# A change to a kernel

A Trainium2 kernel in raw Bass. Each change is traced through the code before it is run; then its result is given, and at the end why.

## The inputs

From the reference program:

~~~python
D_MODEL = 1024
BATCH = 1
SEQ = 1024
DEPTH = 1
DEC_BATCH = 8
DEC_SEQ = 1
PAST_LEN = 1024
PAGE_SIZE = 128
MIX_W = D_MODEL
LRU_W = MIX_W // 2
LRU_BLOCKS = 8
LRU_BW = LRU_W // LRU_BLOCKS
CONV_W = 4
LRU_C = 8.0
N_HEADS = 8
HEAD_DIM = (MIX_W - LRU_W) // N_HEADS
ATT_W = N_HEADS * HEAD_DIM
N_KV_HEADS = 2
KV_GROUP = N_HEADS // N_KV_HEADS
ROT_DIM = HEAD_DIM // 4
ROPE_THETA = 500000.0
IDX_HEADS = 4
IDX_DIM = 64
TOPK_MAX = 256
Q_BLOCK = 128
D_FF = -(-8 * D_MODEL // (3 * 256)) * 256
EPS = 1e-6
IN_SIZES = (LRU_W, LRU_W, ATT_W, N_KV_HEADS * HEAD_DIM, N_KV_HEADS * HEAD_DIM,
            IDX_HEADS * IDX_DIM, IDX_DIM, IDX_HEADS)
IN_W = sum(IN_SIZES)
kernel_name = 'hymba_rglru_dsa_decode_step'
~~~

The reference program's inputs, by name, type and shape:

~~~text
x_prompt: float32 [1, 1024, 1024]
x_sample: float32 [8, 1, 1024]
cache_k: float32 [1, 80, 128, 2, 64]
cache_v: float32 [1, 80, 128, 2, 64]
cache_ik: float32 [1, 80, 128, 64]
state_h: float32 [1, 8, 512]
state_conv: float32 [1, 8, 3, 512]
page_table: int32 [8, 8]
c_prompt: float32 [1, 1024]
c_sample: float32 [8, 1024]
ada_w: float32 [1, 1024, 6144]
ada_b: float32 [1, 6144]
ln1_g: float32 [1, 1024]
w_in: float32 [1, 1024, 2116]
conv_w: float32 [1, 4, 512]
conv_b: float32 [1, 512]
lru_wa: float32 [1, 8, 64, 64]
lru_ba: float32 [1, 512]
lru_wx: float32 [1, 8, 64, 64]
lru_bx: float32 [1, 512]
lru_lambda: float32 [1, 512]
q_norm_g: float32 [1, 64]
k_norm_g: float32 [1, 64]
gn_lru_g: float32 [1, 512]
gn_att_g: float32 [1, 512]
w_out: float32 [1, 1024, 1024]
ln2_g: float32 [1, 1024]
w_gate: float32 [1, 1024, 2816]
w_up: float32 [1, 1024, 2816]
w_down: float32 [1, 2816, 1024]
~~~

## The kernel

This version passes the check below. Parts that the changes do not touch are left out, as marked.

~~~python
from contextlib import ExitStack
import numpy as np
import concourse.bass as bass
from concourse import mybir
P = 128
ALU = mybir.AluOpType
ACT = mybir.ActivationFunctionType
AX = mybir.AxisListType
F32 = mybir.dt.float32
F32R = mybir.dt.float32r
BF16 = mybir.dt.bfloat16
I32 = mybir.dt.int32
D = 1024
KD = D // P
T = 1024
# ... lines 16 to 20 left out
NTT = T // P
ALLT = NTT + 1
LRU = 512
LT = LRU // P
NH, NKV, HD = 8, 2, 64
GRP = NH // NKV
IH = 4
TOPK = 256
QK = NH * HD + NKV * HD
# ... lines 30 to 33 left out
NKEY = PG * P + 1
# ... lines 35 to 39 left out
NEG = -1.0e30
FIRST_SEL = TOPK // P
# ... lines 42 to 46 left out
CHUNKS = [(1792, IQK), (1536, 256), (1024, 256), (1280, 256)]
NQKV = 3 * ALLT
# ... lines 49 to 61 left out
SLOTS = 3
U_ALL = U_FFN + FB * UPB
S_OFF = {}
_o = 0
for _i in range(FIRST_SEL, NTT):
    S_OFF[_i] = _o
    _o += P * (_i + 1)
S_DEC = _o
S_ALL = _o + NKEY
SEL = [(i, P, P * (i + 1), S_OFF[i]) for i in range(FIRST_SEL, NTT)] + [(NTT, NB, NKEY, S_DEC)]
# ... lines 72 to 84 stand in the diff
ADA = 12
ADA_1 = 4
ADA_ORDER = (2, 3, 0, 1) + tuple(range(4, ADA))
HT = T // 2
ACT_NORM = (1, 4, 6)
NG = NTT * NKV
AHEAD = 2
NLG = (AHEAD + 1) * GRP
def tile_of(n):
    return n // NKV
# ... lines 95 to 102 left out
def norm_count(m):
    return sum(q % KD not in ACT_NORM for q in range(m + 1))
def qkv_bit(n):
    return 1 + n * 16 // 26
# ... lines 107 to 113 stand in the diff
    ctx = ExitStack()
    with ctx:
        def sb(name, shape, dt=F32):
# ... lines 117 to 120 left out
        ident = consts[:, C_ID:C_ID + P]
# ... lines 122 to 132 left out
        pt_sb = sb("pt_sb", [1, NB * PG], I32)
        lasts = sb("lasts", [P, 80])
        keyK = sb("keyK", [P, NSEL], I32)
        keyC = sb("keyC", [P, NSEL], I32)
        keyXs = [sb(f"keyX{i}", [P, NSEL], I32) for i in range(2)]
        keyX = keyXs[0]
        keyM = sb("keyM", [P, NSEL], I32)
        keep = sb("keep", [P, NSEL], I32)
        keyN = sb("keyN", [P, NSEL], I32)
        keyL = sb("keyL", [P, 2, NSEL], I32)
        negb = sb("negb", [P, 1])
        cnt = sb("cnt", [P, NSEL])
        rstd = sb("rstd", [P, ALLT, NH + NKV])
# ... lines 146 to 156 left out
        RH, RP = base, base + 2 * KD * NTOK * 4
        size = 2 * KD * NTOK * 4 + 146688 + 1024
        ctx.enter_context(nc.sbuf_tensor("arena", [P, size // 4], F32))
        def at(name, shape, off, dt=F32):
# ... lines 161 to 166 left out
        RING = RP + 60352
# ... lines 168 to 181 left out
        qk = at("qk", [P, ALLT, QK], RP)
        vt = at("vt", [P, ALLT, P], RP + 23040)
        iqk = at("iqk", [P, ALLT, IQK], RP + 27648)
        C_OFF = (RP + 39328, Q5, Q5 + 16384, Q5)
        C_LEN = (KD * IQK * 4, 8192, 8192, 8192)
        craw = [at(f"craw{j}", [P, KD, w], C_OFF[j]) for j, (_, w) in enumerate(CHUNKS)]
        cL = [at(f"cL{j}", [P, KD, w], C_OFF[j], F32R) for j, (_, w) in enumerate(CHUNKS)]
        cH = [at(f"cH{j}", [P, KD, w], C_OFF[j] + C_LEN[j], F32R) for j, (_, w) in enumerate(CHUNKS)]
        score = at("score", [P, S_ALL], RP + 39328)
        early = {i: at(f"early{i}", [P, P * (i + 1)], RP + 12288 + 1536 * (i - 2)) for i in (2, 3)}
        wraw = [at(f"wraw{i}", [P, KD, P], RING + 4096 * i) for i in range(SLOTS)]
        wH = [at(f"wH{i}", [P, KD, P], RING + 12288 + 8192 * i, F32R) for i in range(SLOTS)]
# ... lines 194 to 221 left out
        kT = at("kT", [P, NKV, 2, T], RH, F32R)
# ... lines 223 to 262 left out
        ps = ctx.enter_context(nc.psum_tensor("ps", [P, 8, 512], F32))
# ... lines 264 to 277 left out
        s_nsp = sem("softplus_ready")
# ... lines 279 to 298 left out
        s_craw = [sem(f"chunk_loaded{i}") for i in range(len(CHUNKS) - 1)]
        s_cH = sem("chunk_high")
# ... lines 301 to 303 left out
        s_pq = sem("qkv_proj_done")
        s_pqe = sem("qkv_proj_evacuated")
# ... lines 306 to 311 left out
        s_lmod = sem("late_modulation_ready")
        s_qkr = sem("qk_rotated")
# ... lines 314 to 318 left out
        s_re = sem("scores_relu")
        s_sa = sem("scores_added")
# ... lines 321 to 331 left out
        s_thr = sem("threshold_ready")
        s_sgn = sem("signs_summed")
        s_kept = sem("kept_keys_marked")
        s_sel = sem("selection_done")
        s_wr = [sem(f"unit_loaded{i}") for i in range(SLOTS)]
        s_wH = sem("unit_high")
        s_wL = sem("unit_low")
# ... lines 339 to 349 left out
        s_kl = sem("k_low")
        s_kt = sem("k_transposed")
        s_kte = sem("k_evacuated")
# ... lines 353 to 415 left out
        def _(sp):
# ... lines 417 to 423 left out
            def load_chunk(j):
                c0, w = CHUNKS[j]
                sp.dma_start(craw[j][:], in_src[:, :, c0:c0 + w]).then_inc(s_craw[j % 3], 16)
# ... lines 427 to 473 left out
            def load_unit(u, src, first=False):
                if u >= SLOTS:
                    sp.wait_ge(s_wL, u - SLOTS + 1)
                sp.dma_start(wraw[u % SLOTS][:], src).then_inc(s_wr[u % SLOTS], 16)
# ... lines 478 to 480 left out
            sp.wait_ge(s_sc, IH * (NTT - FIRST_SEL))
# ... lines 482 to 487 left out
            sp.wait_ge(s_pq, ALLT)
            load_chunk(3)
            sp.wait_ge(s_pqe, ALLT)
# ... lines 491 to 510 left out
            sp.wait_ge(s_qkr, 1)
            sp.dma_start(o["k_prompt"][0, 0].rearrange("(t p) k d -> p t (k d)", p=P),
                         qk[:, 0:NTT, NH * HD:QK]).then_inc(s_kvst, 16)
            sp.dma_start(o["k_sample"][0].rearrange("b t k d -> (b t) (k d)"),
                         qk[0:NB, NTT, NH * HD:QK]).then_inc(s_kvst, 16)
# ... lines 516 to 547 left out
            def load_ffn(u, slot, k, f0, n=0):
                sp.wait_ge(s_wL, n + (u - SLOTS + 1))
                if k < 4:
                    src = (gate_src, up_src)[k % 2][:, :, bass.ds(f0 * P + (k // 2) * P, P)]
                    sp.dma_start(wraw[slot][:], src).then_inc(s_wr[slot], 16)
                else:
                    src = a["w_down"][0][bass.ds(f0 * P + (k - 4) * P, P), :]
                    sp.dma_start(wraw[slot][:].rearrange("p k n -> p (k n)"), src).then_inc(s_wr[slot], 16)
# ... lines 556 to 577 left out
        def _(pool):
            pool.memset(wbd[:], 0.0).then_inc(s_wbd0, 1)
            def chunk_low(j):
                pool.wait_ge(s_cH, j + 1)
                pool.tensor_tensor(cL[j][:], craw[j][:], cH[j][:].bitcast(F32), ALU.subtract).then_inc(s_cL, 1)
# ... lines 583 to 601 left out
            pool.drain().then_inc(s_nsp, 1)
            pool.wait_ge(s_spill, 16)
            for i in range(NTT):
# ... lines 605 to 610 left out
                if i >= FIRST_SEL:
# ... lines 612 to 614 left out
                if i >= FIRST_SEL:
                    pool.tensor_tensor(istk[s][:, :, 1, :].bitcast(F32R), q, istk[s][:, :, 0, :], ALU.subtract)
                pool.tensor_tensor(ikstk[s][:, 1].bitcast(F32R), k, ikstk[s][:, 0], ALU.subtract)
                pool.drain().then_inc(s_il, 1)
            def low(u, n=0):
# ... lines 620 to 626 stand in the diff
                h0, h1 = PHASE_HEADS[j]
                return qk[:, :, h0 * HD:h1 * HD].rearrange("p t (h d) -> p t h d", h=h1 - h0)
            def squared(j):
                pool.wait_ge(s_pqe, ALLT * (j + 1))
                pool.tensor_tensor(sqh[j][:].rearrange("p t (h d) -> p t h d", d=HD), heads(j), heads(j),
                                   ALU.mult).then_inc(s_qsq, 1)
            def rotated(j):
# ... lines 634 to 647 left out
                pool.tensor_tensor(x1, t[0], t[1], ALU.subtract)
# ... lines 649 to 655 left out
            def conv(c):
# ... lines 657 to 671 left out
                pool.tensor_scalar(new, new, cw[3], None, ALU.mult)
                pool.drain()
                pool.tensor_tensor(new, new, acc, ALU.add)
# ... lines 675 to 680 stand in the diff
            rotated(1)
            scaled(1)
            squared(2)
# ... lines 684 to 689 left out
            pool.drain().then_inc(s_qkr, 1)
# ... lines 691 to 705 left out
            pool.wait_ge(s_wH, U_ALL)
            pool.tensor_tensor(wlast[2][:], wlast[0][:], wlast[1][:].bitcast(F32), ALU.subtract).then_inc(s_wL, 1)
        @block.scalar
        def _(act):
            A = nc.scalar.activation
            act.wait_ge(s_c, 16 * 3)
            A(c_si[:], c_in[:], ACT.Silu).then_inc(s_csi, 1)
            act.wait_ge(s_clr, 1)
            A(sqj[0:NB, :], xs_in[:], ACT.Square, accum_out=ssq[0:NB, NTT:ALLT])
            act.drain()
            for i in range(NTT):
                act.wait_ge(s_x[i], 16)
                A(sqj[:], xin[:, i, :], ACT.Square, accum_out=ssq[:, i:i + 1])
# ... lines 719 to 721 left out
            A(ssq[:], ssq[:], ACT.Sqrt).then_inc(s_rt, 1)
            act.wait_ge(s_mte, 3)
            A(sp2[:, 0, :], sp2[:, 0, :], ACT.Exp, scale=-1.0).then_inc(s_exl, 1)
            def ada_row(j, rows):
                act.wait_ge(s_adp, j + 1)
                if j >= 2:
# ... lines 728 to 736 stand in the diff
            chunk_high(0)
            ada_row(2, mrow)
            ada_row(3, mrow)
            act.wait_ge(s_gn, 1)
            act.wait_ge(s_t, 1)
            nc.scalar.copy(hH[:, :, T:NTOK], samp[:]).then_inc(s_h, 1)
            def normed_high(m):
                hf, k = m // KD, m % KD
                tok = slice(hf * HT, (hf + 1) * HT)
                if k in ACT_NORM:
                    if m >= 4:
                        act.wait_ge(s_l, m - 2)
                    A(tt[m % 4][:], xhat[:, k, tok], ACT.Identity, bias=mod[:, k, 0:1], scale=g1p[:, k, 0:1])
# ... lines 750 to 752 left out
                nc.scalar.copy(hH[:, k, tok], tt[m % 4][:]).then_inc(s_h, 1)
            def index_evac(n):
# ... lines 755 to 757 left out
                nc.scalar.copy(iqk[0:m, i, :], ps[0:m, INDEX_BANK[i], 0:IQK]).then_inc(s_pje, 1)
            def transposed_evac(i):
                act.wait_ge(s_it, i + 1)
                if i >= FIRST_SEL:
                    nc.scalar.copy(iqT[i][:], ps[:, 4, :].rearrange("p (h t) -> p h t", h=IH))
                nc.scalar.copy(ikT[:, :, i * P:(i + 1) * P],
                               ps[:, 5, 0:256].rearrange("p (r t) -> p r t", r=2))
                act.drain().then_inc(s_ite, 1)
            def page_keys(p):
                act.wait_ge(s_dit, p + 1)
                b0 = 2 if p < 2 else 4
                nc.scalar.copy(ikb[p][:], ps[:, b0:b0 + 2, :].rearrange("p b n -> p (b n)")).then_inc(s_die, 1)
            def scores_relu(i, h0=0, h1=IH):
                w = P * (i + 1)
                for h in range(h0, h1):
                    g = IH * (i - FIRST_SEL) + h
# ... lines 774 to 777 left out
                    A(relu[g % 2][:, 0:w], ps[:, b0:b1, :].rearrange("p b n -> p (b n)")[:, 0:w],
# ... lines 779 to 802 left out
            A(nkey[:], ps[0:32, 6, 0:1], ACT.Relu).then_inc(s_dnr, 1)
# ... lines 804 to 817 left out
            A(reld[:], ps[0:32, 6:8, :].rearrange("p b n -> p (b n)"), ACT.Relu).then_inc(s_dir, 1)
            def qkv_evac(n):
# ... lines 820 to 822 left out
                act.wait_ge(s_pq, n + 1)
                if j == 0:
                    nc.scalar.copy(qk[0:m, i, NH * HD:QK], src[:, 0:P])
                    nc.scalar.copy(vt[0:m, i, :], src[:, P:2 * P])
                    act.drain().then_inc(s_pqe, 1)
                else:
                    nc.scalar.copy(qk[0:m, i, 256 * (j - 1):256 * j], src).then_inc(s_pqe, 1)
            def high(u):
                s = u % SLOTS
                act.wait_ge(s_wr[s], 16 * (u // SLOTS + 1))
                if u >= SLOTS:
                    act.wait_ge(s_un, u - SLOTS + 1)
                nc.scalar.copy(wH[s][:], wraw[s][:]).then_inc(s_wH, 1)
            def signs(r):
                act.wait_ge(s_thr, r + 1)
                for n in range(SEL_ACT, NSEL):
                    i, m, w, off = SEL[n]
                    ins = A(junk[0:m, off:off + w], score[0:m, off:off + w], ACT.Sign, scale=-1.0,
                            bias=keyXs[r % 2][0:m, n:n + 1].bitcast(F32), accum_out=cnt[0:m, n:n + 1])
                act.drain().then_inc(s_sgn, 1)
            def unit_evac(u):
# ... lines 844 to 847 left out
                if u < LT:
                    nc.scalar.copy(cols(xr[:, u, 3:3 + NTOK]), wide(bank))
                else:
                    if u == LT + 2:
                        act.wait_ge(s_xc, LT)
                    A(cols(gel[:, u - LT, :]), wide(bank), ACT.Gelu_apprx_tanh)
                for q in range(4 if u >= 1 else 0):
                    g = 4 * ADA_ORDER[ADA_1 + u - 1] + q
                    A(mod[:, g, :], ps[:, bank + 2, CW + q * 9:CW + q * 9 + 9], ACT.Identity,
                      bias=vec[:, V_ADA + g:V_ADA + g + 1])
                act.drain().then_inc(s_lev, 1)
            act.wait_ge(s_sa, IH * (NTT - FIRST_SEL))
            for r in range(KEY_BITS):
                signs(r)
                for n in range(NQKV):
                    if qkv_bit(n) == r:
                        qkv_evac(n)
                for j, (h0, h1) in enumerate(PHASE_HEADS):
                    if r == PHASE_BIT[j] + 1:
                        act.wait_ge(s_qv, j + 1)
                        A(rstd[:, :, h0:h1], rstd[:, :, h0:h1], ACT.Sqrt).then_inc(s_qr, 1)
# ... lines 869 to 905 stand in the diff
                else:
                    act.wait_ge(s_bt, q_item(2 * i - 1) + 1)
                nc.scalar.copy(stk[:, :, 0, :].bitcast(F32R),
                               qk[:, i, 0:NH * HD].rearrange("p (h d) -> p h d", h=NH)).then_inc(s_qs, 1)
            def q_evac(n):
                act.wait_ge(s_bt, q_item(n) + 1)
                if n > AHEAD:
                    act.wait_ge(s_lg, GRP * (n - AHEAD))
                s = n % (AHEAD + 1)
                nc.scalar.copy(qT[:, GRP * s:GRP * (s + 1), :],
                               ps[:, 4 + q_item(n) % 2, :].rearrange("p (h t) -> p h t", h=GRP)).then_inc(s_bte, 1)
            def exponential(g):
                act.wait_ge(s_lm, g + 1)
                buf = lg[g % NLG][:, 0:P * (tile_of(g // GRP) + 1)]
                A(buf, buf, ACT.Exp, bias=nb[:, g % NLG:g % NLG + 1], scale=-1.0,
                  accum_out=psum_r[:, g % NLG:g % NLG + 1]).then_inc(s_ex, 1)
            def probs_out(n, step):
# ... lines 923 to 925 left out
                    act.wait_ge(s_pv, kb - 3)
                nc.scalar.copy(pT[kb % 4][:], ps[:, 4 + item % 2, :]).then_inc(s_bte, 1)
            q_high(0)
# ... lines 929 to 934 stand in the diff
                i, new = tile_of(n), n + AHEAD
                if new < NG:
                    q_evac(new)
                    if new % NKV == 1 and tile_of(new) + 1 < NTT:
                        q_high(tile_of(new) + 1)
                for step in range(max(GRP + 1, i + 1)):
                    if step <= i:
# ... lines 942 to 947 stand in the diff
                else:
                    A(gsq[:, n, 0:T].rearrange("p (t n) -> p t n", t=NTT), attT[:, 0:NTT, n - LT, :],
                      ACT.Square).then_inc(s_gsq, 1)
            def page_keys_out(b):
# ... lines 952 to 955 left out
                nc.scalar.copy(kbT[s][:, 0:1024], ps[:, 4:6, :].rearrange("p b n -> p (b n)")).then_inc(s_dke, 1)
                if b == 0:
                    act.wait_ge(s_dqe, 2)
                nc.scalar.copy(kbT[s][:, 1024:1025], knew[:, b:b + 1]).then_inc(s_dke, 1)
            def group_root(n):
                act.wait_ge(s_gv, n + 1)
                r = (rstd[:, :, 0:2], nr[1][:, T:NTOK])[n]
                A(r, r, ACT.Sqrt).then_inc(s_gr, 1)
            def mix_source(c, n):
                t0, w = OUT_CHUNKS[c]
                if n < LT:
                    return gel[:, n, t0:t0 + w], slice(t0, t0 + w)
                p0 = OUT_PROMPT[c]
                return attT[:, t0 // P:(t0 + p0) // P, n - LT, :], slice(t0, t0 + p0)
            def mix_high(c, n):
# ... lines 971 to 975 left out
                nc.scalar.copy(dst, src).then_inc(s_gH, 1)
            def squared(g):
# ... lines 978 to 986 left out
                A(dst, xT[:, n, t0:t0 + w], ACT.Square).then_inc(s_sq2, 1)
            def root2(c):
                t0, w = OUT_CHUNKS[c]
                act.wait_ge(s_v2, c + 1)
                A(nr2[:, t0:t0 + w], nr2[:, t0:t0 + w], ACT.Sqrt).then_inc(s_r2, 1)
            def normed2_high(c, d):
                t0, w = OUT_CHUNKS[c][0], OUT_PROMPT[c]
                act.wait_ge(s_t2, KD * c + d + 1)
                A(h2H[:, d, t0:t0 + w], n2[d % 2][:, 0:w], ACT.Identity,
                  bias=mod[:, 24 + d, 0:1]).then_inc(s_h2, 1)
# ... lines 997 to 1015 left out
            nc.scalar.copy(nr[1][:, 0:T], ps[:, 6:8, :].rearrange("p b n -> p (b n)")).then_inc(s_gr, 1)
# ... lines 1017 to 1023 left out
            A(dlg[:], dlg[:], ACT.Exp, bias=dsm[:, 1:2], scale=SCALE, accum_out=dsm[:, 2:3]).then_inc(s_dex, 1)
# ... lines 1025 to 1043 left out
            A(gss[:], attT[:, NTT, :, 0:NB], ACT.Square).then_inc(s_gsq, 1)
            squared(3)
            high(U_OUT + 7)
            for g in range(4, NU_OUT):
# ... lines 1048 to 1051 left out
                if g == KD:
                    act.wait_ge(s_gt, 3 * KD + 1)
                    nc.scalar.copy(mixH[:, LT:KD, T:NTOK], attT[:, NTT, :, 0:NB]).then_inc(s_gH, 1)
# ... lines 1055 to 1063 left out
            nc.scalar.copy(h2H[:, :, T:NTOK], samp[:]).then_inc(s_h2, 1)
            for d in range(KD):
                t0, w = OUT_CHUNKS[2][0], OUT_PROMPT[2]
                act.wait_ge(s_t2, 2 * KD + d + 2)
                A(h2H[:, d, t0:t0 + w], n2[d % 2][:, 0:w], ACT.Identity,
                  bias=mod[:, 24 + d, 0:1]).then_inc(s_h2, 1)
            def split(u, i=None):
                s = u % SLOTS
                act.wait_ge(s_wr[s], (i * 64 if i is not None else 0) + 16 * (u // SLOTS + 1))
                nc.scalar.copy(wH[s][:], wraw[s][:]).then_inc(s_wH, 1)
# ... lines 1074 to 1079 left out
            def gate_act(f, par, b, i=None):
# ... lines 1081 to 1084 left out
                A(cols(sg[:]), wide(0), ACT.Silu).then_inc(s_sg, 1)
            def product_high(f, par, b, i=None):
                n2 = i * 4 if i is not None else 0
                act.wait_ge(s_af, n2 + (2 * b + f + 2))
                nc.scalar.copy(aH[:, 2 * par + f, :], af[:]).then_inc(s_aH, 1)
# ... lines 1090 to 1116 left out
            nc.scalar.copy(wlast[1][:], wlast[0][:]).then_inc(s_wH, 1)
            for i in range(ALLT):
                m = P if i < NTT else NB
                act.wait_ge(s_yt, 2 * i + 1)
                nc.scalar.copy(yo[i][0:m, 0:512], ps[0:m, 2 * (i % 3), :]).then_inc(s_yea, 1)
                if i < Y_SPLIT:
                    act.wait_ge(s_yt, 2 * i + 2)
                    nc.scalar.copy(yo[i][0:m, 512:D], ps[0:m, 2 * (i % 3) + 1, :]).then_inc(s_yea, 1)
        @block.vector
        def _(dve):
# ... lines 1127 to 1198 left out
            def low_half(m0, m1):
                for m in range(m0, m1):
# ... lines 1201 to 1205 left out
                    V.tensor_tensor(hL[:, k, tok], tt[m % 4][:], hH[:, k, tok].bitcast(F32),
                                    ALU.subtract).then_inc(s_l, 1)
# ... lines 1208 to 1210 left out
            V.tensor_tensor(hL[:, :, T:NTOK], samp[:], hH[:, :, T:NTOK].bitcast(F32), ALU.subtract).then_inc(s_l, 1)
# ... lines 1212 to 1239 left out
            def scores_added(i, sc):
                w = P * (i + 1)
                for h in range(IH):
# ... lines 1243 to 1245 left out
                    if h == 0:
                        V.tensor_scalar(sc, relu[g % 2][:, 0:w], iw, None, ALU.mult).then_inc(s_sa, 1)
                    else:
                        stt(sc, relu[g % 2][:, 0:w], iw, sc, ALU.mult, ALU.add).then_inc(s_sa, 1)
# ... lines 1250 to 1258 left out
            for n in range(SEL_ACT, NSEL):
                V.memset(bounds[:, n:n + 1], float(SEL[n][2] - 2 * TOPK + 1))
# ... lines 1261 to 1272 left out
            def chunk_low(j):
                dve.wait_ge(s_cH, j + 1)
                V.tensor_tensor(cL[j][:], craw[j][:], cH[j][:].bitcast(F32), ALU.subtract).then_inc(s_cL, 1)
# ... lines 1276 to 1284 left out
            for i in (2, 3):
                w = P * i
                V.tensor_copy(score[:, S_OFF[i]:S_OFF[i] + w], early[i][:, 0:w])
                V.tensor_tensor(score[:, S_OFF[i] + w:S_OFF[i] + w + P], early[i][:, w:w + P], caus, ALU.add)
            for i in range(4, NTT):
                sc = score[:, S_OFF[i]:S_OFF[i] + P * (i + 1)]
                scores_added(i, sc)
                V.tensor_tensor(sc[:, P * i:P * (i + 1)], sc[:, P * i:P * (i + 1)], caus, ALU.add)
                dve.drain()
            dve.wait_ge(s_dsc, 1)
            V.tensor_copy(score[0:NB, S_DEC:S_DEC + 1024], ps[0:NB, 4:6, :].rearrange("p b n -> p (b n)"))
            V.tensor_copy(score[0:NB, S_DEC + 1024:S_DEC + 1025], ps[0:NB, 6, 0:1])
            V.memset(keyX[:], 0)
            dve.drain()
            def count(op, thr, n0=0, n1=NSEL):
                for n in range(n0, n1):
                    i, m, w, off = SEL[n]
                    V.tensor_scalar(junk[0:m, off:off + w], score[0:m, off:off + w], thr[0:m, n:n + 1].bitcast(F32), 0.0,
                                    op, ALU.add, accum_out=cnt[0:m, n:n + 1])
            def candidates(r):
                now, dropped = keyXs[r % 2], keyXs[(r + 1) % 2]
# ... lines 1306 to 1316 stand in the diff
                V.tensor_scalar(keyM[:], keyM[:], -1, -2147483648, ALU.bitwise_xor, ALU.bitwise_or)
# ... lines 1318 to 1323 stand in the diff
            dve.drain().then_inc(s_thr, 1)
            def ada_row_late(j):
                dve.wait_ge(s_adp, j + 1)
# ... lines 1327 to 1330 left out
            for r in range(KEY_BITS):
                candidates(r)
                count(ALU.is_ge, keyXs[r % 2], 0, SEL_ACT)
                dve.drain()
                V.tensor_tensor(keep[:, 0:SEL_ACT], cnt[:, 0:SEL_ACT], limit[:, 0:SEL_ACT], ALU.is_ge)
                for j, (h0, h1) in enumerate(PHASE_HEADS):
# ... lines 1337 to 1347 left out
                for u in range(LT + 1):
                    if unit_bit(u) + 1 == r:
                        ada_row_late(ADA_1 + u)
# ... lines 1351 to 1357 stand in the diff
            V.tensor_tensor(keyK[:], keyX[:], keyM[:], ALU.bitwise_xor)
            dve.drain()
            ada_row_late(ADA_1 + 5)
# ... lines 1361 to 1372 left out
            V.tensor_tensor(keyC[:], keyL[:, 1, :], keyL[:, 0, :], ALU.bitwise_or)
            dve.drain()
            top_mask(keyC)
            V.tensor_tensor(keyX[:], keyC[:], keyM[:], ALU.bitwise_xor)
# ... lines 1377 to 1379 left out
            V.tensor_scalar(keep[:, SEL_ACT:], cnt[:, SEL_ACT:], float(TOPK), None, ALU.is_ge)
            dve.drain()
            V.copy_predicated(keyK[:, SEL_ACT:], keep[:, SEL_ACT:], keyC[:, SEL_ACT:])
            dve.drain()
            top_mask(keyK)
            V.tensor_tensor(keyX[:], keyK[:], keyM[:], ALU.bitwise_xor)
            dve.drain()
            V.tensor_scalar(keyN[:], keyX[:], 0x7FFFFFFF, None, ALU.bitwise_and)
            V.memset(keyC[:], 0)
            dve.drain()
            V.tensor_scalar(keep[:], keyN[:], float(1 << 23), None, ALU.is_lt)
            dve.drain()
            V.copy_predicated(keyX[:], keep[:], keyC[:])
# ... lines 1393 to 1398 left out
            def ties(n):
                i, m, w, off = SEL[n]
                thr = keyX[0:m, n:n + 1].bitcast(F32)
                sc = score[0:m, off:off + w]
                e, p = eqb[0:m, 0:w], preb[0:m, 0:w]
                V.tensor_scalar(e, sc, thr, None, ALU.is_equal)
                dve.drain()
                V.tensor_tensor_scan(p, e, e, 0.0, ALU.add, ALU.max)
                dve.drain()
                stt(e, p, cnt[0:m, n:n + 1], e, ALU.is_le, ALU.mult)
# ... lines 1409 to 1445 stand in the diff
            dve.drain()
            def scan(c):
                a, h = ga[c], gg[c]
# ... lines 1449 to 1459 left out
            def q_low(i):
                dve.wait_ge(s_qs, i + 1)
                V.tensor_tensor(stk[:, :, 1, :].bitcast(F32R),
                                qk[:, i, 0:NH * HD].rearrange("p (h d) -> p h d", h=NH), stk[:, :, 0, :],
                                ALU.subtract).then_inc(s_ql, 1)
            def masked(g):
# ... lines 1466 to 1471 stand in the diff
                    dve.wait_ge(s_bt, first_item(last) + tile_of(last) + 1)
                bias = score[:, S_OFF[i]:S_OFF[i] + w] if i >= FIRST_SEL else cmask[:, 2 * P - w:]
                src = ps[:, 2 * (g % 2):2 * (g % 2) + 2, :].rearrange("p b n -> p (b n)")[:, 0:w]
                V.tensor_tensor_reduce(lg[g % NLG][:, 0:w], src, bias, -SCALE, 3.0e38, ALU.add, ALU.min,
                                       accum_out=nb[:, g % NLG:g % NLG + 1]).then_inc(s_lm, 1)
            def inverse(n):
                s = GRP * (n % (AHEAD + 1))
                dve.wait_ge(s_ex, GRP * (n + 1))
                V.reciprocal(pinv[:, s:s + GRP], psum_r[:, s:s + GRP])
            def scaled_probs(g):
                buf = lg[g % NLG][:, 0:P * (tile_of(g // GRP) + 1)]
                V.tensor_scalar(buf, buf, pinv[:, g % NLG:g % NLG + 1], None, ALU.mult).then_inc(s_pn, 1)
            def place(n):
                i, kv = n // NKV, n % NKV
                dve.wait_ge(s_pv, key_count(n + 1))
# ... lines 1487 to 1496 stand in the diff
            for h in range(GRP):
                scaled_probs(h)
            for n in range(NG):
# ... lines 1500 to 1503 left out
                for step in range(GRP):
                    if new < NG:
                        masked(GRP * new + step)
                    if n + 1 < NG:
                        scaled_probs(GRP * (n + 1) + step)
                    if step == 1 and n >= 1:
                        place(n - 1)
                if new < NG and new % NKV == 1 and tile_of(new) + 1 < NTT:
                    q_low(tile_of(new) + 1)
                if n in SCAN_AT:
                    scan(SCAN_AT.index(n))
# ... lines 1515 to 1556 left out
            def mix_low(c, n):
# ... lines 1558 to 1562 left out
                V.tensor_tensor(lo, src, hi, ALU.subtract).then_inc(s_gL, 1)
# ... lines 1564 to 1601 left out
            def normed2_low(c, d):
                t0, w = OUT_CHUNKS[c][0], OUT_PROMPT[c]
                dve.wait_ge(s_h2, KD * c + (c == 2) + d + 1)
                stt(h2L[:, d, t0:t0 + w], n2[d % 2][:, 0:w], mod[:, 24 + d, 0:1],
                    h2H[:, d, t0:t0 + w].bitcast(F32), ALU.add, ALU.subtract).then_inc(s_l2, 1)
# ... lines 1607 to 1681 left out
            V.tensor_tensor(mixL[:, LT:KD, T:NTOK], sample, mixH[:, LT:KD, T:NTOK].bitcast(F32),
                            ALU.subtract).then_inc(s_gL, 1)
# ... lines 1684 to 1713 left out
            V.tensor_tensor(h2L[:, :, T:NTOK], samp[:], h2H[:, :, T:NTOK].bitcast(F32),
                            ALU.subtract).then_inc(s_l2, 1)
# ... lines 1716 to 1735 left out
            def product_low(f, par, b, i=None):
                n2 = i * 4 if i is not None else 0
                dve.wait_ge(s_aH, n2 + (2 * b + f + 1))
                V.tensor_tensor(aL[:, 2 * par + f, :], af[:], aH[:, 2 * par + f, :].bitcast(F32),
                                ALU.subtract).then_inc(s_aL, 1)
# ... lines 1741 to 1774 left out
        def _(pe):
# ... lines 1776 to 1944 left out
            for n in range(NQKV):
# ... lines 1946 to 1949 left out
                if n == 0:
                    pe.wait_ge(s_re, IH * (NTT - FIRST_SEL))
                if n == 4:
                    pe.wait_ge(s_thr, 1)
                if n >= 6:
                    pe.wait_ge(s_pqe, n - 5)
                for k in range(KD):
                    act_h, act_l = hH[:, k, i * P:i * P + m], hL[:, k, i * P:i * P + m]
                    dst = ps[0:m, QKV_BANK[n % 6], 0:256]
                    mm(dst, act_h, cH[j][:, k, :], start=(k == 0), stop=False)
# ... lines 1960 to 1966 stand in the diff
                for k in range(KD):
                    g = 32 * (k % 4)
                    ins = mm(ps[g:g + 32, 6, :], cT[:, k, :], adb[:, k, :], start=(k < 4), stop=(k >= KD - 4))
# ... lines 1970 to 1976 left out
            def unit(u, hi, lo, b0):
                s = u % SLOTS
                for k in range(KD):
                    for c in range(NCH):
                        cc = slice(c * CW, (c + 1) * CW)
                        dst = ps[:, b0 + c, 0:CW]
                        mm(dst, wH[s][:, k, :], hi[:, k, cc], start=(k == 0), stop=False)
                        mm(dst, wH[s][:, k, :], lo[:, k, cc], start=False, stop=False)
                        ins = mm(dst, wL[s][:, k, :], hi[:, k, cc], start=False, stop=(k == KD - 1))
                ins.then_inc(s_un, 1)
            for u in range(NU_LRU):
                pe.wait_ge(s_wL, u + 1)
                pe.wait_ge(s_pqe, 24 if u == 0 else NQKV)
# ... lines 1990 to 1992 left out
                if u == 0:
                    pe.wait_ge(s_pqe, NQKV)
                else:
# ... lines 1996 to 2001 stand in the diff
                    if c == 0:
                        pe.wait_ge(s_lev, NU_LRU)
                    else:
                        pe.wait_ge(s_gs, 2 * c - 1 + gate)
                    for n in range(NCH):
                        ins = mm(ps[:, 3 * gate + n, 0:CW], wbd[:, gate, c, :],
                                 xr[:, c, 3 + n * CW:3 + (n + 1) * CW], start=True, stop=True)
# ... lines 2009 to 2026 stand in the diff
                item = q_item(n)
                pe.wait_ge(s_ql, tile_of(n) + 1)
                if item >= 2:
                    pe.wait_ge(s_bte, item - 1)
                for h in range(GRP):
                    ins = tr(ps[:, 4 + item % 2, h * P:(h + 1) * P],
                             stk[:, GRP * (n % 2) + h].rearrange("p r d -> p (r d)"), ident)
                ins.then_inc(s_bt, 1)
            def logits(g):
                n = g // GRP
                if g % GRP == 0:
# ... lines 2038 to 2040 left out
                for n0, w in halves(P * (tile_of(n) + 1)):
                    dst = ps[:, 2 * (g % 2) + n0 // 512, 0:w]
                    q = qT[:, g % NLG, :]
                    mm(dst, q, kT[:, n % 2, 0, n0:n0 + w], start=True, stop=False)
                    ins = mm(dst, q, kT[:, n % 2, 1, n0:n0 + w], start=False, stop=True)
                ins.then_inc(s_lg, 1)
            def transposed(n, k):
                item = first_item(n) + k
                if k == 0:
                    pe.wait_ge(s_pn, GRP * (n + 1))
                pe.wait_ge(s_bte, item - 1)
                for h in range(GRP):
                    ins = tr(ps[:, 4 + item % 2, h * P:(h + 1) * P],
                             lg[(GRP * n + h) % NLG][:, k * P:(k + 1) * P], ident)
                ins.then_inc(s_bt, 1)
            def mixed(n, k):
# ... lines 2057 to 2060 left out
                value = vt[:, k, (n % NKV) * HD:(n % NKV + 1) * HD]
# ... lines 2062 to 2068 left out
            for g in range(AHEAD * GRP):
# ... lines 2070 to 2085 left out
            pe.wait_ge(s_sel, NSEL)
# ... lines 2087 to 2092 left out
            tr(ps[:, 7, 32:40], qk[0:NB, NTT, NH * HD:QK], ident[0:NB, 0:NB]).then_inc(s_dqt, 1)
            tr(ps[0:80, 3, 0:P], lasts[:], ident).then_inc(s_lt, 1)
# ... lines 2095 to 2332 left out
def kernel(**inputs):
# ... lines 2334 to 2338 left out
    arrays, ins, outs = {}, {}, {}
# ... lines 2340 to 2342 left out
        ins[name] = nc.dram_tensor("in_" + name, x.shape, _mybir.dt.from_np(x.dtype), kind="ExternalInput").ap()
    x = table()
    arrays["in_consts"] = x
    ins["consts"] = nc.dram_tensor("in_consts", x.shape, _mybir.dt.from_np(x.dtype), kind="ExternalInput").ap()
# ... lines 2347 to 2351 left out
~~~

## The check

Each version is built for the chip and then run in the instruction-level simulator with its race detector on. The run must end, and the outputs must be finite and agree with the reference within bounds. A version can fail by a data race, a semaphore race, a deadlock, NaN or inf, wrong values, a read of memory that it has not written, or a refusal by the build. The simulator fills memory that was never written with NaN and refuses most reads of bytes that still belong to an earlier tile.

## Change 1, to the kernel above

~~~diff
--- before.py
+++ after.py
@@ -72,13 +72,13 @@
 NSEL = len(SEL)
 SEL_ACT = 4
 KEY_BITS = 32
-CHUNK3_BIT = 9
 def score_banks(i, g):
     return (2 + g % 2, 3 + g % 2) if i < 4 else (2 * (g % 2), 2 * (g % 2) + 2)
 PHASE_BIT = (8, 14, 20)
 PHASE_HEADS = ((NH, NH + NKV), (0, NH // 2), (NH // 2, NH))
 UNIT_BIT = (20, 22, 25, 27, 30, 32, 32, 32)
 SCAN_AT = (1, 3, 5, 7)
+CONVERT_AT = (3, 5, 7, 9, 11)
 Y_SPLIT = 5
 Y_AFTER = (10, 13, 17, 19, 21)
 DN_BANKS = (6, 7, 0, 1, 2)
@@ -107,7 +107,7 @@
 def unit_bit(u):
     return UNIT_BIT[u]
 def high_bit(u):
-    return 2 + u if u < SLOTS else unit_bit(u - SLOTS)
+    return unit_bit(u - SLOTS)
 def halves(w):
     return [(a, min(512, w - a)) for a in range(0, w, 512)]
 def build(nc, a, o):
@@ -620,7 +620,11 @@
                 s = u % SLOTS
                 pool.wait_ge(s_wH, n + (u + 1))
                 pool.tensor_tensor(wL[s][:], wraw[s][:], wH[s][:].bitcast(F32), ALU.subtract).then_inc(s_wL, 1)
+            pool.wait_ge(s_thr, 1)
             for u in range(SLOTS):
+                pool.wait_ge(s_wr[u], 16)
+                pool.tensor_copy(wH[u][:], wraw[u][:])
+                pool.drain().then_inc(s_wH, 1)
                 low(u)
             rope_p = consts[:, C_ROPE:C_SEL].rearrange("p (t r) -> p t r", t=ALLT)
             def heads(j):
@@ -675,6 +679,10 @@
                 pool.drain().then_inc(s_xc, 1)
             squared(0)
             rotated(0)
+            pool.wait_ge(s_craw[0], 32)
+            pool.wait_ge(s_pq, ALLT)
+            pool.tensor_copy(cH[3][:], craw[3][:])
+            pool.drain().then_inc(s_cH, 1)
             chunk_low(3)
             scaled(0)
             squared(1)
@@ -728,9 +736,7 @@
                     act.wait_ge(s_modk, j - 1)
                 nc.scalar.copy(rows[j % 2][:], ps[:, 3 + j % 2, :]).then_inc(s_row, 1)
             def chunk_high(j):
-                act.wait_ge(s_craw[j % 3], 16 * (j // 3 + 1))
-                if j == 3:
-                    act.wait_ge(s_pq, ALLT)
+                act.wait_ge(s_craw[j], 16)
                 nc.scalar.copy(cH[j][:], craw[j][:]).then_inc(s_cH, 1)
             ada_row(0, mrow)
             ada_row(1, mrow)
@@ -869,37 +875,44 @@
                 for u in range(NU_LRU):
                     if unit_bit(u) == r:
                         unit_evac(u)
-                    if high_bit(u) == r:
+                    if u >= SLOTS and high_bit(u) == r:
                         high(u)
-                if r == CHUNK3_BIT:
-                    chunk_high(3)
             for u in range(NU_LRU):
                 if unit_bit(u) >= KEY_BITS:
                     unit_evac(u)
                     if u + SLOTS < NU_LRU:
                         high(u + SLOTS)
-            act.wait_ge(s_nsp, 1)
-            for c in range(LT):
+            def gates(c):
                 act.wait_ge(s_gp, 2 * c + 1)
                 A(cols(ga[c][:]), wide(0), ACT.Sigmoid, bias=vec[:, V_BA + c:V_BA + c + 1]).then_inc(s_gs, 1)
                 act.wait_ge(s_gp, 2 * c + 2)
                 A(cols(gg[c][:]), wide(3), ACT.Sigmoid, bias=vec[:, V_BX + c:V_BX + c + 1]).then_inc(s_gs, 1)
                 act.drain()
                 A(gt[c][:], ga[c][:], ACT.Tanh, scale=nsp[:, 1, c:c + 1])
+            def keys_high(i):
+                act.wait_ge(s_kt, i + 1)
+                nc.scalar.copy(kT[:, :, 0, 2 * i * P:2 * (i + 1) * P],
+                               ps[:, 6 + i % 2, :].rearrange("p (k t) -> p k t", k=NKV)).then_inc(s_kte, 1)
+            def converted(n):
+                i, m, w, off = SEL[n]
+                act.wait_ge(s_kept, n + 1)
+                sc = score[0:m, off:off + w]
+                A(sc, sc, ACT.Identity, scale=-NEG, bias=negb[0:m, :]).then_inc(s_sel, 1)
+            act.wait_ge(s_nsp, 1)
+            gates(0)
+            gates(1)
+            gates(2)
+            keys_high(0)
+            gates(3)
+            keys_high(1)
+            keys_high(2)
             act.drain()
             for c in range(LT):
                 A(ga[c][:], ga[c][:], ACT.Exp, scale=nsp[:, 0, c:c + 1]).then_inc(s_ga, 1)
-            for i in range(NTT // 2):
-                act.wait_ge(s_kt, i + 1)
-                nc.scalar.copy(kT[:, :, 0, 2 * i * P:2 * (i + 1) * P],
-                               ps[:, 6 + i % 2, :].rearrange("p (k t) -> p k t", k=NKV)).then_inc(s_kte, 1)
+            keys_high(3)
             for c in range(LT):
                 act.wait_ge(s_lu, c + 1)
                 A(gt[c][:], gt[c][:], ACT.Sqrt).then_inc(s_lq, 1)
-            for n, (i, m, w, off) in enumerate(SEL):
-                act.wait_ge(s_kept, n + 1)
-                sc = score[0:m, off:off + w]
-                A(sc, sc, ACT.Identity, scale=-NEG, bias=negb[0:m, :]).then_inc(s_sel, 1)
             def q_high(i):
                 if i == 0:
                     act.wait_ge(s_qkr, 1)
@@ -929,6 +942,8 @@
             q_evac(0)
             q_evac(1)
             q_high(1)
+            converted(0)
+            converted(1)
             for g in range(AHEAD * GRP):
                 exponential(g)
             for n in range(NG):
@@ -942,6 +957,8 @@
                         probs_out(n, step)
                     if new < NG and 1 <= step <= GRP:
                         exponential(GRP * new + step - 1)
+                if n in CONVERT_AT:
+                    converted(2 + CONVERT_AT.index(n))
             def group_square(n):
                 if n < LT:
                     A(gsq[:, n, :], gel[:, n, :], ACT.Square).then_inc(s_gsq, 1)
@@ -1306,11 +1323,11 @@
                 m = 1 << (KEY_BITS - 1 - r)
                 if r == 0:
                     V.memset(dropped[:], -0x40000001)
-                    V.memset(keyC[:], 0x40000000)
+                    V.memset(raised, 0x40000000)
                 else:
-                    for n, dst in enumerate((dropped, keyC)):
+                    for n, dst in enumerate((dropped[:], raised)):
                         bit = flips[:, 2 * r - 2 + n:2 * r - 1 + n].to_broadcast([P, NSEL])
-                        V.tensor_tensor(dst[:], now[:], bit, ALU.bitwise_xor)
+                        V.tensor_tensor(dst, now[:], bit, ALU.bitwise_xor)
             def top_mask(key):
                 V.tensor_scalar(keyM[:], key[:], 31, None, ALU.arith_shift_right)
                 dve.drain()
@@ -1318,6 +1335,7 @@
                 dve.drain()
             V.memset(negb[:], NEG)
             limit, flips = ps[:, 7, 440:440 + NSEL], ps[:, 7, 448:510].bitcast(I32)
+            raised = ps[:, 7, 432:432 + NSEL].bitcast(I32)
             V.tensor_copy(limit, bounds[:])
             V.tensor_copy(flips, bits[:])
             dve.wait_ge(s_kvst, 32)
@@ -1351,7 +1369,7 @@
                 dve.wait_ge(s_sgn, r + 1)
                 V.tensor_tensor(keep[:, SEL_ACT:], limit[:, SEL_ACT:], cnt[:, SEL_ACT:], ALU.is_ge)
                 dve.drain()
-                V.copy_predicated(keyXs[(r + 1) % 2][:], keep[:], keyC[:]).then_inc(s_thr, 1)
+                V.copy_predicated(keyXs[(r + 1) % 2][:], keep[:], raised).then_inc(s_thr, 1)
                 dve.drain()
             V.tensor_scalar(keyM[:], keyX[:], 31, -2147483648, ALU.arith_shift_right, ALU.bitwise_or)
             dve.drain()
@@ -1409,37 +1427,43 @@
                 dve.drain()
                 stt(sc, sc, thr, e, ALU.is_gt, ALU.add)
                 dve.drain().then_inc(s_kept, 1)
+            def keys_low(i):
+                dve.wait_ge(s_kte, i + 1)
+                keys = slice(2 * i * P, 2 * (i + 1) * P)
+                V.tensor_tensor(kT[:, :, 1, keys], ps[:, 6 + i % 2, :].rearrange("p (k t) -> p k t", k=NKV),
+                                kT[:, :, 0, keys].bitcast(F32), ALU.subtract).then_inc(s_kl, 1)
             ties(0)
             ties(1)
             ada_row_late(ADA_1 + 7)
             ties(2)
             ties(3)
-            ties(4)
-            ties(5)
-            ties(6)
             dve.wait_ge(s_modk, ADA)
             g0 = 4 * ADA_ORDER[ADA - 1]
             V.tensor_tensor(mod[:, g0:g0 + 4, :], ps[:, 6, 0:4 * (1 + NB)].rearrange("p (g b) -> p g b", b=1 + NB),
                             vec[:, V_ADA + g0:V_ADA + g0 + 4].unsqueeze(2).to_broadcast([P, 4, 1 + NB]), ALU.add)
             dve.wait_ge(s_lev, NU_LRU)
             dve.drain().then_inc(s_lmod, 1)
+            ties(4)
+            keys_low(0)
+            ties(5)
+            keys_low(1)
+            ties(6)
             V.memset(cmask[:, 0:P], 0.0)
             V.tensor_copy(cmask[:, P:2 * P], caus)
             dve.drain().then_inc(s_cm, 1)
-            for c in range(LT):
+            def gated(c):
                 dve.wait_ge(s_gs, 2 * c + 2)
                 V.tensor_tensor(gg[c][:], gg[c][:], xr[:, c, 3:3 + NTOK], ALU.mult)
+            keys_low(2)
+            for c in range(LT):
+                gated(c)
             dve.drain()
             for c in range(LT):
                 dve.wait_ge(s_ga, c + 1)
                 V.tensor_tensor(xr[:, c, 3:3 + NTOK], ga[c][:], ga[c][:], ALU.mult)
                 dve.drain()
                 stt(gt[c][:], xr[:, c, 3:3 + NTOK], 1.0, gt[c][:], ALU.add, ALU.mult).then_inc(s_lu, 1)
-            for i in range(NTT // 2):
-                dve.wait_ge(s_kte, i + 1)
-                keys = slice(2 * i * P, 2 * (i + 1) * P)
-                V.tensor_tensor(kT[:, :, 1, keys], ps[:, 6 + i % 2, :].rearrange("p (k t) -> p k t", k=NKV),
-                                kT[:, :, 0, keys].bitcast(F32), ALU.subtract).then_inc(s_kl, 1)
+            keys_low(3)
             for c in range(LT):
                 dve.wait_ge(s_lq, c + 1)
                 V.tensor_tensor(gg[c][:], gg[c][:], gt[c][:], ALU.mult)
@@ -1466,6 +1490,8 @@
                 n = g // GRP
                 i = tile_of(n)
                 w = P * (i + 1)
+                if i >= FIRST_SEL and g % (GRP * NKV) == 0:
+                    dve.wait_ge(s_sel, i - FIRST_SEL + 1)
                 dve.wait_ge(s_lg, g + 1)
                 if n > AHEAD:
                     last = n - AHEAD - 1
@@ -1487,10 +1513,9 @@
                 V.tensor_copy(attT[:, i, 2 * kv:2 * kv + 2, :],
                               ps[:, 6 + n % 2, 0:2 * P].rearrange("p (c t) -> p c t", c=2)).then_inc(s_hd, 1)
             q_low(0)
-            q_low(1)
-            dve.wait_ge(s_sel, NSEL)
             for g in range(AHEAD * GRP):
                 masked(g)
+            q_low(1)
             dve.wait_ge(s_kvst, 96)
             inverse(0)
             dve.drain()
@@ -1960,7 +1985,6 @@
                     mm(dst, act_h, cL[j][:, k, :], start=False, stop=False)
                     ins = mm(dst, act_l, cH[j][:, k, :], start=False, stop=(k == KD - 1))
                 ins.then_inc(s_pq, 1)
-            pe.wait_ge(s_pqe, NQKV)
             def ada_late(j):
                 pe.wait_ge(s_ada[0], 16 * (j - ADA_1 + 2))
                 pe.wait_ge(s_row, j)
@@ -1996,6 +2020,17 @@
                     ada_columns_late(ADA_1 + u - 1, 3 * ((u + 1) % 2) + 2, CW)
                 ada_late(ADA_1 + u)
             pe.wait_ge(s_wbd, 64)
+            def keys_turned(i):
+                if i >= 2:
+                    pe.wait_ge(s_kl, i - 1)
+                for k in range(NKV):
+                    for t in range(2):
+                        n = 2 * k + t
+                        for half in range(2):
+                            ins = mm(ps[half * HD:(half + 1) * HD, 6 + i % 2, n * P:(n + 1) * P],
+                                     qk[:, 2 * i + t, (NH + k) * HD:(NH + k + 1) * HD], ident, start=True, stop=True)
+                ins.then_inc(s_kt, 1)
+            pe.wait_ge(s_qkr, 1)
             for c in range(LT):
                 pe.wait_ge(s_xc, c + 1)
                 for gate in range(2):
@@ -2009,18 +2044,12 @@
                     ins.then_inc(s_gp, 1)
                 if c == 0:
                     ada_columns_late(ADA - 1, 6, 0)
-            pe.wait_ge(s_lmod, 1)
-            pe.wait_ge(s_qkr, 1)
-            for i in range(NTT // 2):
-                if i >= 2:
-                    pe.wait_ge(s_kl, i - 1)
-                for k in range(NKV):
-                    for t in range(2):
-                        n = 2 * k + t
-                        for half in range(2):
-                            ins = mm(ps[half * HD:(half + 1) * HD, 6 + i % 2, n * P:(n + 1) * P],
-                                     qk[:, 2 * i + t, (NH + k) * HD:(NH + k + 1) * HD], ident, start=True, stop=True)
-                ins.then_inc(s_kt, 1)
+                else:
+                    if c == 2:
+                        pe.wait_ge(s_lmod, 1)
+                        keys_turned(0)
+            for i in range(1, NTT // 2):
+                keys_turned(i)
             pe.wait_ge(s_kl, NTT // 2)
             pe.wait_ge(s_gs, 2 * LT)
             def q_transposed(n):
~~~

### Trace

1. Hunks in order.
 - Constants: CHUNK3_BIT removed, CONVERT_AT added, `high_bit` shortened.
 - Pool: makes wH[0..2] itself after `s_thr` >= 1, incrementing `s_wH`.
 - Pool: makes cH[3], incrementing `s_cH`.
 - ACT: `chunk_high` now for j 0..2 only; bit loop loses high(0..2) and chunk 3.
 - ACT: gates and `keys_high` interleave (banks 6/7, `s_kt`, `s_kte`); `converted` moves into the attention loop (`s_kept`, `s_sel`).
 - DVE: the raised candidate moves from keyC to `raised`, bank 7 columns 432..438.
 - DVE: ties interleave with `keys_low`; `s_lmod` earlier; `masked` waits on `s_sel`; `q_low(1)` after `masked(0..7)`.
 - PE: one `s_pqe` wait removed; key transposes move among the gates; `s_qkr` wait moves up.

2. Unit highs on Pool. `pool.wait_ge(s_wr[u], 16)` covers the DMA; `pool.drain().then_inc(s_wH, 1)` precedes `low(u)`, which waits `s_wH` >= u+1, so the Q7 cores are ordered. Both tiles are SBUF, and Pool already writes F32R tiles. Could ACT's high(3) increment `s_wH` before Pool's second or third? high(3) waits `s_un` >= 1; PE's unit 0 waits `s_pqe` >= 24; projections 18..23 need cL[3], which Pool makes after all three units. Counts 1..3 precede 4. SP's reload of wraw[0] waits `s_wL` >= 1, after both Pool reads.

3. Does `s_thr` >= 1 come early enough to clobber what lay in the ring? Its first increment is a DVE drain after all scores and the `s_dsc` copy, so the indexer's reads are past. The score tile ends at 39328 + 4*5249 = 60324, below RING at 60352. Of later users only signs and counts write scratch, and they run through all 32 bits beside the ring in the earlier schedule too.

4. Chunk 3. Pool has passed `s_pqe` >= 9 in squared(0), waits `s_craw[0]` >= 32 (chunk 0 gave 16, chunk 3 another 16) and `s_pq` >= 9. cH[3] lies at Q5+8192, the bytes of cH[1], whose readers are DVE's chunk_low(1), before `s_thr`, and projections 0..8: done. Could the fourth `s_cH` increment meet a wait meant for ACT's third? ACT's three precede its evacuations, hence `s_pqe` = 9, hence Pool; DVE's chunk_low waits precede `s_thr`. SP loads after `s_pq` >= 9, so ACT's wait for 16 on `s_craw[0]` is long met. Ordered.

5. `raised`. Columns 432..438 stop before limit at 440..446 and flips at 448..509. It is int32, four bytes, as PSUM writes by VectorE require. `V.tensor_tensor(dst, now[:], bit, ...)` has one PSUM input (flips); `copy_predicated` has keep in SBUF and raised in PSUM. The Trainium skill's PSUM page allows at most one tensor input from PSUM; both comply. Writes and reads are separated by drains in every trip; r = 0 memsets it, and r = 31 writes keyXs[0], which is keyX. keyC is rewritten before later use. The shown PE targets during the bits are banks 0..6.

6. Removed `pe.wait_ge(s_pqe, NQKV)`. Projections 24..26 may now be unevacuated when unit 0 starts. Which banks does unit 0 take? `ada_columns_late(ADA_1 + u - 1, 3 * ((u + 1) % 2) + 2, CW)` writes what unit_evac(u) reads at bank+2, so unit u uses 3*((u+1)%2): unit 0 has 3..5, unit 1 has 0..2. Waiting for 24 frees list positions 3..5 of QKV_BANK, last used by 21..23. That list is left out. Unit 1 and the first late row wait NQKV. No conflict is shown.

7. Gates and keys, PE against ACT. c = 0 needs `s_lev`; c = 1 needs `s_gs` 1, 2; c = 2 needs 3, 4, then `s_lmod` and keys_turned(0). ACT finishes gates(2) and waits `s_kt` >= 1. `s_lmod` needs ties(0..3), `s_modk` (PE, after c = 0) and `s_lev`: nothing from gates 2. Next c = 3 needs `s_gs` 5, 6: met. keys_turned(2) needs `s_kl` 1 from keys_low(0), after ties(4); keys_turned(3) needs 2, after ties(5). keys_low(2) needs `s_kte` 3, which ACT gives after gates(3). gated(3) needs `s_gs` 8, already issued by then. ACT's Exps follow, then keys_high(3) with `s_kt` 4. The circle does not close.

8. Banks there: gates use 0..5, keys 6 and 7. Bank 6's late columns are read before `s_lmod`; DVE's last use of bank 7 is also before it. Each reuse of bank 6 or 7 waits on `s_kl`, which follows ACT's read.

9. kT lies at RH over the prompt activations. keys_high(0) follows `s_kt`, and PE completes matmuls in program order, so the units' reads are finished. Could eqb or preb share RH, now that ties(4..6) run beside kT writes? Their placement is left out. ties(0) and ties(1) run with no shown wait for the last units, which still read hH, so scratch there would already collide. Rotated keys are covered by `s_qkr`, moved above the gates; Pool's shown work before it needs no gate.

10. Conversions. SEL has 7 entries. ACT does 0 and 1 first, then 2..6 at the ends of n = 3, 5, 7, 9, 11. DVE waits for `s_sel` 1 at g = 16 (loop n = 2), 2 at n = 4, 3 at n = 6, 4 at n = 8, 5 at n = 10, 6 at n = 12. Each value comes earlier in ACT's loop. The decode row gives 7, which PE waits for after its loop. `s_kept` is produced before attention. In-place reads and writes are ordered; the second kv head follows on the same DVE queue.

11. q_low(1) after masked(0..7): masked(7) needs `s_lg` 8. PE turns queries 0 and 1 from `s_ql` 1; query 2 needs `s_ql` 2. Would PE turn query 2 before its first eight logits? Those call lines are left out. ACT evacuates query 2 only inside the loop, after eight exponentials, matching a turn inside PE's loop. q_high(1) needs only the turn of query 1, so `s_qs` 2 arrives.

12. Forecast: the traced waits close. The riskiest access is unit 0's PSUM write beside late projection evacuations, closed by `pe.wait_ge(s_pqe, 24 if u == 0 else NQKV)` with banks 3..5; next is the query order of step 11. A pass is expected.

Verdict before the run: it passes the check (chance of passing: 80 in 100).

### Result

The version passed the check.

## Why change 1 passed

A near version failed with a data race:

~~~text
RaceCondition: Single-core race (core 0)
WRITE(wL1_96) without proper synchronization with prior op READ(relu0_112) which is DVE instruction #237, but this WRITE is only synchronized with DVE instructions through #233.
[cut]
~~~

From that version to this one (the hunks that bear on the fault; 5 others are left out):

~~~diff
--- before.py
+++ after.py
@@ -621,4 +621,5 @@
                 pool.wait_ge(s_wH, n + (u + 1))
                 pool.tensor_tensor(wL[s][:], wraw[s][:], wH[s][:].bitcast(F32), ALU.subtract).then_inc(s_wL, 1)
+            pool.wait_ge(s_thr, 1)
             for u in range(SLOTS):
                 pool.wait_ge(s_wr[u], 16)
~~~

The place most likely to break is the split of units 0 to 2, moved from ACT to Pool. The message shows that `wL1` shares bytes with `relu0`, which DVE reads; the read is likely the last uses of `relu[g % 2]` in `scores_added`.

Before the change, ACT ran `high(0)` to `high(2)` at bits 2 to 4, after `signs(r)` had waited on `s_thr`. Pool's `low(u)` waits on `s_wH`, so it inherited that order. With the split on Pool, `s_wH` comes from Pool itself, and `pool.wait_ge(s_wr[u], 16)` shows that a load landed, not that DVE's last `relu` reads are over.

The near version lacked `pool.wait_ge(s_thr, 1)`. Its message says the write is ordered with DVE only through #233, while the read is #237.

The added line closes this. The first `s_thr` increment is `dve.drain().then_inc(s_thr, 1)`, after every `scores_added` call. The Trainium skill calls VectorE's queue strict FIFO, and its PSUM page says a drain waits for the engine to go fully idle.

The deciding rule comes from the message: a write over bytes another engine reads needs a semaphore path from that read. The 5 other differing hunks are left out, so what they touch cannot be checked here. The simulator's pass settles nothing about the chip.

The trace in hindsight. One clause is false: step 3 says that of later users "only signs and counts write scratch", but `ties` writes `eqb` and `preb`, and Pool's `squared` writes `sqh`, after `s_thr` >= 1 too. The rest of step 3 decided it: it asked whether `s_thr` >= 1 "come[s] early enough to clobber what lay in the ring" and closed that with the DVE drain after the scores, whose semaphore the near version's Pool did not wait on before the split. It did not name `relu`, whose offset is left out.

Recounted: 39328 + 4*5249 = 60324, below 60352.

Step 6 (`QKV_BANK` and the unit banks), step 9 (`eqb`, `preb` and what lies under `kT`) and step 11 (the PE call order) rested on left-out lines. For this simulator run, the pass settles those doubts.

To carry over. When a first step moves to another engine, list what the old engine had already waited for. If the moved writes land on bytes an earlier phase reads, check that the new engine waits on a semaphore raised after those reads; the wait for the load need not show it.
